# A change to a kernel

A Trainium2 kernel in Tile. Each change is traced through the code before it is run; then its result is given, and at the end why.

## The inputs

From the reference program:

~~~python
D_MODEL = 1024
BATCH = 1
SEQ = 512
DEPTH = 2
GRID_W = 64
CTX_LEN = 256
MLA_HEADS = 8
MLA_Q_RANK = 256
MLA_KV_RANK = 128
MLA_NOPE = 64
MLA_ROPE = 32
MLA_V = 64
MLA_QK = MLA_NOPE + MLA_ROPE
MLA_W = MLA_HEADS * MLA_V
SWA_HEADS = 8
SWA_KV_HEADS = 2
SWA_DIM = 64
SWA_W = SWA_HEADS * SWA_DIM
WINDOW = 128
DIFF_HEADS = 4
DIFF_DIM = 64
DIFF_W = DIFF_HEADS * 2 * DIFF_DIM
D_FF = 4 * D_MODEL
N_MOD = 6
Q_BLOCK = 128
ROPE_BASE = 10000.0
EPS = 1e-6
NEG_INF = -1e30
MLA_SCALE = MLA_QK ** -0.5
SWA_SCALE = SWA_DIM ** -0.5
DIFF_SCALE = DIFF_DIM ** -0.5
IN_SPLITS = (MLA_Q_RANK, MLA_KV_RANK, MLA_ROPE,
             SWA_HEADS * SWA_DIM, SWA_KV_HEADS * SWA_DIM, SWA_KV_HEADS * SWA_DIM,
             DIFF_W, DIFF_W, DIFF_W,
             D_MODEL, D_MODEL, D_MODEL)
IN_COLS = sum(IN_SPLITS)
kernel_name = "hybrid_dit_mla_swa_diff_prefix"
~~~

The reference program's inputs, by name, type and shape:

~~~text
x: float32 [1, 512, 1024]
c: float32 [1, 1024]
ctx: float32 [1, 256, 1024]
c_ctx: float32 [1024]
w_mod: float32 [2, 1024, 6144]
b_mod: float32 [2, 6144]
g_norm_attn: float32 [2, 1024]
g_norm_mlp: float32 [2, 1024]
w_in: float32 [2, 1024, 5792]
g_q_lora: float32 [2, 256]
w_uq: float32 [2, 256, 768]
g_kv_lora: float32 [2, 128]
w_ukv: float32 [2, 128, 1024]
g_mla_q: float32 [2, 96]
g_mla_k: float32 [2, 96]
w_up_mla: float32 [2, 512, 1024]
g_swa_q: float32 [2, 64]
g_swa_k: float32 [2, 64]
swa_sink: float32 [2, 8]
w_up_swa: float32 [2, 512, 1024]
g_diff_q: float32 [2, 64]
g_diff_k: float32 [2, 64]
lambda_q1: float32 [2, 64]
lambda_k1: float32 [2, 64]
lambda_q2: float32 [2, 64]
lambda_k2: float32 [2, 64]
g_diff_sub: float32 [2, 128]
w_up_diff: float32 [2, 512, 1024]
w_o: float32 [2, 1024, 1024]
w_mlp_in: float32 [2, 1024, 4096]
w_mlp_out: float32 [2, 4096, 1024]
~~~

## The kernel

This version passes the check below. Parts that the changes do not touch are left out, as marked.

~~~python
import math
import numpy as np
import concourse.bass as bass
from concourse import mybir
F32 = mybir.dt.float32
F32R = mybir.dt.float32r
I32 = mybir.dt.int32
BF16 = mybir.dt.bfloat16
AF = mybir.ActivationFunctionType
ALU = mybir.AluOpType
AX = mybir.AxisListType.X
D = 1024
KT = 8
LAT = 512
CTX = 256
T = LAT + CTX
NT = 6
DEPTH = 2
EPS = 1e-6
NEG = -1e30
MLA_SCALE = 96 ** -0.5
HD_SCALE = 64 ** -0.5
C_QLAT, C_KVLAT, C_KPE, C_SQ, C_SK, C_SV, C_DQ, C_DK, C_DV, C_G = (
# ... lines 24 to 26 left out
V_MQ, V_MK, V_SQ, V_SK, V_DQ, V_DK, V_SINK, V_L = 0, 96, 192, 256, 320, 384, 448, 456
NV = 456 + 256
P_GA, P_GM, P_BM, P_GQ, P_GKV, P_GS = 0, 8, 16, 64, 66, 67
NP_ = 68
K_ID, K_O1024, K_O128, K_COS, K_SIN, K_COSM, K_SINM, K_MA, K_MB = (
    0, 128, 130, 258, 386, 514, 578, 642, 1282)
NK = 1282 + 512
def _consts():
# ... lines 35 to 41 left out
    for rot, kc, ks in ((64, K_COS, K_SIN), (32, K_COSM, K_SINM)):
        half = rot // 2
        fr = (np.float32(10000.0) ** (-np.arange(0, half, 2, dtype=np.float32) / np.float32(half))).astype(np.float32)
        a = np.concatenate([row[:, None] * fr, col[:, None] * fr], axis=1).astype(np.float32)
        n = half
        k[:, kc:kc + 4 * n] = np.cos(a).reshape(4, 128, n).transpose(1, 0, 2).reshape(128, 4 * n)
        k[:, ks:ks + 4 * n] = np.sin(a).reshape(4, 128, n).transpose(1, 0, 2).reshape(128, 4 * n)
    i = np.arange(128)[:, None]
    j = np.arange(128)[None, :]
    left = np.where(i <= j, 0.0, NEG)
    right = np.where(j <= i, 0.0, NEG)
# ... lines 53 to 73 left out
    def rows(a):
        return a.reshape(DEPTH, KT, 128, -1)
# ... lines 76 to 96 left out
    o["wmo"] = f(a.reshape(DEPTH, 8, 4, 128, 1024))
    o["vb"] = f(np.concatenate([
        g["g_mla_q"][:, qp], g["g_mla_k"][:, qp], g["g_swa_q"][:, PERM64], g["g_swa_k"][:, PERM64],
        g["g_diff_q"][:, PERM64], g["g_diff_k"][:, PERM64], g["swa_sink"],
        g["lambda_q1"], g["lambda_k1"], g["lambda_q2"], g["lambda_k2"]], axis=1))
    pv = np.concatenate([
        g["g_norm_attn"].reshape(DEPTH, 8, 128), g["g_norm_mlp"].reshape(DEPTH, 8, 128),
        g["b_mod"].reshape(DEPTH, 48, 128), g["g_q_lora"].reshape(DEPTH, 2, 128),
        g["g_kv_lora"].reshape(DEPTH, 1, 128), g["g_diff_sub"].reshape(DEPTH, 1, 128)], axis=1)
    o["vp"] = f(pv.transpose(0, 2, 1))
    o["kc"] = _consts()
    return o
class Build:
    def __init__(self, tc, ins, out):
        self.tc = tc
        self.nc = tc.nc
        self.ins = ins
        self.out = out
        self.n = 0
        self.mq = []
        self.gains = {}
        self.F1, self.WD, self.WC = 0.5, 2.0, 0.4
        self.px = 0
    def nm(self, s):
        self.n += 1
        return f"{s}{self.n}"
    def S(self, name, dt=F32):
        return self.sp.tile([128, 768], dt, tag="S", bufs=self.NS, name=self.nm(name))
    def Dt(self, name, dt=F32):
        return self.ph.tile([128, 1536], dt, tag="D", bufs=self.ND, name=self.nm(name))
    def R(self, name, dt=F32):
        return self.ph.tile([128, 768], dt, tag="R", bufs=self.NR, name=self.nm(name))
    def tiny(self, name, n=32):
        return self.sp.tile([128, n], F32, tag=f"t{n}", bufs=2 if n == 64 else 8, name=self.nm(name))
    def psS(self, name):
        return self.pp.tile([128, 1024], F32, tag="S", bufs=2, name=self.nm(name))
    def psx(self, name):
        self.px += 1
        if self.px % 3 == 0:
            return self.psS(name)[:, 0:512]
        return self.psm(name) if self.px % 3 == 1 else self.psd(name)
    def psm(self, name):
        return self.pp.tile([128, 512], F32, tag="m", bufs=2, name=self.nm(name))
    def psd(self, name):
        return self.pp.tile([128, 512], F32, tag="d", bufs=2, name=self.nm(name))
    def psb(self, name):
        self.px += 1
        return self.psm(name) if self.px % 2 else self.psd(name)
    def piece(self, src, n=1024):
        nc = self.nc
        raw = self.sp.tile([128, 1024], F32, tag="wr", bufs=self.WR, name=self.nm("wr"))
        nc.sync.dma_start(raw[:, :n], src)
        hi = self.sp.tile([128, 1024], F32R, tag="wh", bufs=self.WH, name=self.nm("wh"))
        nc.scalar.activation(out=hi[:, :n], in_=raw[:, :n], func=AF.Copy)
        lo = self.sp.tile([128, 1024], F32R, tag="wl", bufs=self.WH, name=self.nm("wl"))
        nc.gpsimd.tensor_tensor(out=lo[:, :n], in0=raw[:, :n], in1=hi[:, :n].bitcast(F32), op=ALU.subtract)
        return hi, lo
    def mm3(self, out, ah, al, bh, bl, start, stop):
        mm = self.nc.tensor.matmul
        mm(out, lhsT=ah, rhs=bh, start=start, stop=False)
        mm(out, lhsT=ah, rhs=bl, start=False, stop=False)
        mm(out, lhsT=al, rhs=bh, start=False, stop=stop)
    def dense(self, ps, w, x, c):
        for _ in self.dense_steps(ps, w, x, c):
            pass
    def dense_steps(self, ps, w, x, c):
        n = len(w)
        mm = self.nc.tensor.matmul
        for i, ((wh, wl), (xh, xl)) in enumerate(zip(w, x)):
            mm(ps, lhsT=wh, rhs=xh[:, c], start=i == 0, stop=False)
            mm(ps, lhsT=wh, rhs=xl[:, c], start=False, stop=False)
            mm(ps, lhsT=wl, rhs=xh[:, c], start=False, stop=i == n - 1)
            yield
    def split_sb(self, src, n=768):
        nc = self.nc
        hi, lo = self.S("sh", F32R), self.S("sl", F32R)
        nc.scalar.activation(out=hi[:, :n], in_=src[:, :n], func=AF.Copy)
        nc.vector.tensor_tensor(out=lo[:, :n], in0=src[:, :n], in1=hi[:, :n].bitcast(F32), op=ALU.subtract)
        return hi, lo
    def mod_start(self, kinds):
        nc = self.nc
        self.ms = {}
        for s in (0, 1):
            self.ms[s] = self.ph.tile([128, 1024], F32, tag=f"silu{s}", bufs=1, name=self.nm("silu"))
            nc.sync.dma_start(self.ms[s], self.silu[s].partition_broadcast(128))
        self.mq = [(l, kd, j, ss) for l, kd, ss in kinds for j in range(8)]
    def mod_step(self, n):
        nc = self.nc
        for _ in range(n):
# ... lines 186 to 189 left out
            raw = self.ph.tile([128, 1024], F32, tag="wm", bufs=self.NM, name=self.nm("wm"))
            nc.sync.dma_start(raw, self.ins["wmod"][l, jt])
            for s in streams:
                dump = self.ph.tile([128, 1024], BF16, tag="dump", bufs=1, name=self.nm("dump"))
# ... lines 194 to 201 left out
    def mod_pe(self, w, ks, ps):
        for i, k in enumerate(ks):
            for g in range(4):
                self.nc.tensor.matmul(ps[32 * g:32 * g + 32, 0:128], lhsT=self.sl[:, k, :],
                                      rhs=w[:, i * 512 + g * 128:i * 512 + g * 128 + 128], start=k == 0, stop=k == KT - 1,
                                      tile_position=(0, 32 * g))
    def mod_out(self, ps, pt):
        e = self.ph.tile([128, 128], F32, tag="me", bufs=2, name=self.nm("me"))
        self.nc.scalar.activation(out=e, in_=ps[:, 0:128], func=AF.Copy)
        self.nc.tensor.transpose(pt, e, self.ident)
        return pt.rearrange("p (g r) -> p g r", r=32)
    def mod_first(self, q):
        nc = self.nc
        w = self.ph.tile([128, 4096], F32, tag="wm0", bufs=3, name=self.nm("wm0"))
        nc.sync.dma_start(w, self.ins["wm0"][q])
        ps = self.psm("pm")
        self.mod_pe(w, range(KT), ps)
        yield
        v = self.mod_out(ps, self.psm("pmt")[:, 0:128]).rearrange("p (a j) r -> p a j r", a=2)
        c = slice(2 * q, 2 * q + 2)
        for s in range(2):
# ... lines 223 to 225 left out
    def mod_units(self, n):
        nc = self.nc
        for _ in range(n):
# ... lines 229 to 232 left out
            w = self.ph.tile([128, 1024], F32, tag="wm", bufs=self.NM, name=self.nm("wm"))
# ... lines 234 to 243 left out
    def first_norm(self, x, h):
        nc = self.nc
        acc = self.S("acc0")
        for k in range(KT):
            self.add_square(acc, x[k], k, slice(0, 768), self.P("sq"), nc.vector)
        with self.tc.manual_schedule(engines={mybir.EngineType.PE}):
            return self.first_products(x, h, acc)
    def first_products(self, x, h, acc):
        nc = self.nc
        dg = self.rows_rsq(acc, NT, self.kc[:, K_O1024:K_O1024 + 2])
        r = self.ph.tile([128, 768], F32, tag="rb", bufs=1, name="rb")
        for _ in self.mod_first(0):
            pass
        for c in (slice(0, 512), slice(512, 768)):
            ps = self.psm("nr")[:, :c.stop - c.start]
            nc.tensor.matmul(ps, lhsT=self.kc[:, K_O128:K_O128 + 128], rhs=dg[:, c], start=True, stop=True)
            nc.scalar.activation(out=r[:, c], in_=ps, func=AF.Copy)
        w = self.wpieces([self.ins["wb"][0, 0, i] for i in range(2)], 4, 256)
        out = []
        for _ in range(2):
            t = self.psS("pq")
            out += [t[:, 0:256], t[:, 512:768]]
        out += [self.psd("pq")[:, 0:256] for _ in range(2)]
        for q in range(4):
            nxt = self.mod_first(q + 1) if q < 3 else iter(())
            for k in (2 * q, 2 * q + 1):
                next(nxt, None)
                t = self.P("nt")
                for s, c in enumerate((slice(0, 512), slice(512, 768))):
# ... lines 273 to 283 left out
    def norm_gain(self, l, which, s, k=None):
        nc = self.nc
        key = (l, which, s)
        if key not in self.gains:
            self.gains[key] = self.kp.tile([128, 8], F32, name=self.nm("A"))
            c = slice(0, 8)
        elif k is None:
            return self.gains[key]
        if k is not None:
            if k % 2:
                return self.gains[key]
# ... lines 295 to 297 left out
        nc.vector.scalar_tensor_tensor(out=a[:, c], in0=self.mod[l][s][:, kd * 8 + c.start:kd * 8 + c.stop], scalar=1.0,
                                       in1=self.vp[l][:, pg + c.start:pg + c.stop], op0=ALU.add, op1=ALU.mult)
        nc.vector.tensor_scalar(out=a[:, c], in0=a[:, c], scalar1=128.0, scalar2=None, op0=ALU.mult)
        return a
    def add_square(self, acc, x, j, c, sq, eng):
        nc = self.nc
        if j == 0:
            nc.scalar.activation(out=acc[:, c], in_=x[:, c], func=AF.Square)
            return
        nc.scalar.activation(out=sq[:, c], in_=x[:, c], func=AF.Square)
        eng.tensor_tensor(out=acc[:, c], in0=acc[:, c], in1=sq[:, c], op=ALU.add)
    def rows_rsq(self, sq, nt, ones):
        nc = self.nc
        st = self.psm("st")
        for t in range(nt):
            nc.tensor.matmul(st[:, 2 * t:2 * t + 2], lhsT=sq[:, t * 128:t * 128 + 128], rhs=ones, start=True, stop=True)
        r = self.rsq_small(st[:, 0:2 * nt].rearrange("p (t o) -> p t o", o=2)[:, :, 0], nt, 1.0)
        dg = self.P("dg")
        nc.vector.tensor_tensor(out=dg[:, :nt * 128].rearrange("p (t q) -> p t q", t=nt),
                                in0=self.ident.unsqueeze(1).to_broadcast([128, nt, 128]),
                                in1=r.unsqueeze(2).to_broadcast([128, nt, 128]), op=ALU.mult)
        return dg
    def rows_bcast(self, dg, nt, name):
        nc = self.nc
        ps = self.psS(name)
        for c0 in range(0, nt * 128, 512):
            c = slice(c0, min(c0 + 512, nt * 128))
            nc.tensor.matmul(ps[:, c], lhsT=self.kc[:, K_O128:K_O128 + 128], rhs=dg[:, c], start=True, stop=True)
        return ps
    def norm_apply(self, acc, x, h, c, gain, shift, hold):
# ... lines 328 to 331 left out
        for k in range(KT):
            if hold and k >= KT - self.NM:
                t = self.ph.tile([128, 1024], F32, tag="wm", bufs=self.NM, name=self.nm("nt"))
# ... lines 335 to 354 left out
    def sumsq(self, raw, m, d):
        nc = self.nc
        sq = self.Dt("sqs")
        ss = self.tiny("ss")[:, :m]
        nc.scalar.activation(out=sq[:, :m * d], in_=raw, func=AF.Square)
        nc.vector.tensor_reduce(out=ss, in_=sq[:, :m * d].rearrange("p (m d) -> p m d", d=d), axis=AX, op=ALU.add)
        return ss
    def scale_rows(self, raw, r, m, d):
        v = raw.rearrange("p (m d) -> p m d", d=d)
        self.nc.vector.tensor_tensor(out=v, in0=v, in1=r.unsqueeze(2).to_broadcast([128, m, d]), op=ALU.mult)
# ... lines 365 to 377 left out
    def wpieces(self, aps, per, n):
        r = []
        for ap in aps:
            hi, lo = self.piece(ap, per * n)
            r += [(hi[:, q * n:(q + 1) * n], lo[:, q * n:(q + 1) * n]) for q in range(per)]
        return r
# ... lines 384 to 400 left out
    def phase1(self, l, h, nq, pre):
        nc, ins = self.nc, self.ins
        NQ = nq * 128
        vb = self.vb[l]
        qt = list(range(nq))
        at = list(range(6))
# ... lines 407 to 409 left out
        gsc = self.ph.tile([128, 128], F32, tag="gsc", bufs=1, name=self.nm("gsc"))
# ... lines 411 to 415 left out
        tt = [self.ph.tile([128, 1024], F32, tag="tab", bufs=2, name=self.nm("tab")) for _ in range(2)]
        for ti, (nm_, g) in enumerate(gains.items()):
            t = tt[ti // 2][:, ti % 2 * 512:ti % 2 * 512 + 512]
            C = t[:, 0:256].rearrange("p (t d) -> p t d", t=4)
# ... lines 420 to 430 left out
        mg = self.ph.tile([128, 96], F32, tag="mg", bufs=1, name=self.nm("mg"))
# ... lines 432 to 435 left out
        t = self.ph.tile([128, 512], F32, tag="tabm", bufs=1, name=self.nm("tabm"))
        mt = {}
        for i, (nm_, g) in enumerate((("q", vb[:, V_MQ + 64:V_MQ + 96]), ("k", mg[:, 64:96]))):
            C = t[:, i * 256:i * 256 + 128].rearrange("p (t d) -> p t d", t=4)
# ... lines 440 to 450 left out
        def dram(n, w):
            return dr.tile([128, w], F32, name=self.nm(n))
        rq = self.Dt("rq")
        def evq(i, ps):
            nc.scalar.activation(out=rq[:, i * 256:i * 256 + 256], in_=ps[:, 0:256], func=AF.Copy)
        if l == 0:
            for i in qt:
                evq(i, pre[i])
        else:
            w = self.wpieces([ins["wb"][l, 0, i] for i in range(2)], 4, 256)
            self.bproj(h, w, 256, qt, evq)
            pre()
        rkv, rsk, rsv = self.S("rkv"), self.S("rsk"), self.S("rsv")
        rpe = self.ph.tile([128, 192], F32, tag="rpe", bufs=2, name=self.nm("rpe"))
        def ev(i, ps):
            nc.scalar.activation(out=rkv[:, i * 128:i * 128 + 128], in_=ps[:, 0:128], func=AF.Copy)
            nc.scalar.activation(out=rpe[:, i * 32:i * 32 + 32], in_=ps[:, 128:160], func=AF.Copy)
            nc.scalar.activation(out=rsk[:, i * 128:i * 128 + 128], in_=ps[:, 160:288], func=AF.Copy)
            nc.scalar.activation(out=rsv[:, i * 128:i * 128 + 128], in_=ps[:, 288:416], func=AF.Copy)
        self.bproj(h, self.wpieces([ins["wkvs"][l, i] for i in range(4)], 2, 416), 416, at, ev)
        sc["vs"] = dram("vs", 768)
        nc.sync.dma_start(sc["vs"], rsv)
        def lora(raw, kts, nt, gcol):
# ... lines 474 to 478 left out
            for k in range(kts):
                hi, lo = self.S("lh", F32R), self.S("ll", F32R)
                for t0 in range(0, nt, 4):
                    tn = min(4, nt - t0)
                    ps = self.psS("pt")
                    for q in range(tn):
                        o = (t0 + q) * w + k * 128
                        nc.tensor.transpose(ps[:, q * 128:q * 128 + 128], raw[:, o:o + 128], self.ident)
                    c = slice(t0 * 128, (t0 + tn) * 128)
                    g = self.vp[l][:, gcol + k:gcol + k + 1]
                    nc.scalar.activation(out=hi[:, c], in_=ps[:, :tn * 128], func=AF.Copy, scale=g)
                    nc.vector.scalar_tensor_tensor(out=lo[:, c], in0=ps[:, :tn * 128], scalar=g,
                                                   in1=hi[:, c].bitcast(F32), op0=ALU.mult, op1=ALU.subtract)
# ... lines 492 to 499 left out
        sspe = self.ph.tile([128, 8], F32, tag="sspe", bufs=1, name=self.nm("sspe"))
        nc.vector.tensor_copy(sspe[:, 0:6], self.sumsq(rpe, 6, 32))
        kpr = self.ph.tile([128, 192], F32, tag="rpe", bufs=2, name=self.nm("kpr"))
# ... lines 503 to 513 left out
        def chunk256(ci, tiles):
            w = self.wpieces([ins["wb"][l, ci, i] for i in range(2)], 4, 256)
            raw = self.Dt("raw")
            nt = len(tiles)
            v = raw[:, :256 * nt].rearrange("p (a t d) -> p a t d", a=2, t=nt)
            def e(i, ps):
                nc.scalar.activation(out=v[:, :, i, :], in_=ps[:, 0:256].rearrange("p (a d) -> p a d", a=2),
                                     func=AF.Copy)
            self.bproj(h, w, 256, tiles, e)
            return raw
        def qk_chunk(ci, tiles, kind, key):
            raw = chunk256(ci, tiles)
            nt = len(tiles)
            m = 4 * nt
            f = raw[:, :m * 64]
            ss = self.sumsq(f, m, 64)
            self.rope_pairs(f, 2, nt, tabs[kind], gains[kind])
            self.scale_rows(f, self.rsq_small(ss, m, 64), m, 64)
            for a in range(2):
                d = dram(key, nt * 128)
                nc.sync.dma_start(d, raw[:, a * nt * 128:(a + 1) * nt * 128])
                sc.setdefault(key, []).append(d)
        qT = lora(rq, 2, nq, P_GQ)
        kw, kwl = self.piece(ins["wukv"][l])
        def ukv(ci):
            raw = self.Dt("rawkv")
            v = raw.rearrange("p (a t d) -> p a t d", a=2, t=6)
            def e(i, ps):
                nc.scalar.activation(out=v[:, :, i, :], in_=ps[:, 0:256].rearrange("p (a d) -> p a d", a=2),
                                     func=AF.Copy)
            cs = slice(ci * 256, ci * 256 + 256)
            self.bproj(kvT, [(kw[:, cs], kwl[:, cs])], 256, at, e)
# ... lines 546 to 571 left out
        def uq(ci):
            wh, wl = self.piece(ins["wuq"][l, ci], 768)
            rl = self.Dt("rl")
            rc = self.S("rc") if nq > 4 else None
            lv = rl.rearrange("p (h t d) -> p h t d", h=4, t=4)
            cv = rc.rearrange("p (h t d) -> p h t d", h=4, t=2) if nq > 4 else None
            def e(i, ps):
                o = lv[:, :, i, :] if i < 4 else cv[:, :, i - 4, :]
                nc.scalar.activation(out=o, in_=ps[:, 0:384].rearrange("p (h d) -> p h d", h=4), func=AF.Copy)
            self.bproj(qT, [(wh[:, k * 384:k * 384 + 384], wl[:, k * 384:k * 384 + 384]) for k in range(2)], 384, qt, e)
            ss = self.sumsq(rl, 16, 96)
# ... lines 583 to 591 left out
            if nq > 4:
                r = self.rsq_small(self.sumsq(rc, 8, 96), 8, 96)
                self.scale_rows(rc, r, 8, 96)
                pe = rc.rearrange("p (m d) -> p m d", d=96)[:, :, 64:96]
                nc.vector.tensor_tensor(out=pe, in0=pe, in1=vb[:, V_MQ + 64:V_MQ + 96].unsqueeze(1)
                                        .to_broadcast([128, 8, 32]), op=ALU.mult)
            for hh in range(4):
                d = dram("qm", NQ // 128 * 96)
                nc.sync.dma_start(d[:, 0:384], rl[:, hh * 384:hh * 384 + 384])
                if nq > 4:
                    nc.sync.dma_start(d[:, 384:576], rc[:, hh * 192:hh * 192 + 192])
                sc.setdefault("qm", []).append(d)
        def dvc(ci):
            raw = chunk256(ci, at)
            for a in range(2):
                d = dram("vd", 768)
                nc.sync.dma_start(d, raw[:, a * 768:a * 768 + 768])
                sc.setdefault("vd", []).append(d)
        for f in (
                lambda: qk_chunk(1, qt, "sq", "qs"), lambda: ukv(0), lambda: qk_chunk(5, at, "dk", "kd"), lambda: uq(0),
                lambda: dvc(7), lambda: ukv(2), lambda: qk_chunk(6, at, "dk", "kd"), lambda: ukv(1),
                lambda: qk_chunk(2, qt, "sq", "qs"), lambda: uq(1), lambda: dvc(8), lambda: ukv(3),
                lambda: qk_chunk(3, qt, "dq", "qd"), lambda: qk_chunk(4, qt, "dq", "qd")):
            f()
            if l == 0:
                self.mod_units(2)
        return sc
    def transp(self, tok, w, nt, evac):
        for t0 in range(0, nt, 4):
            tn = min(4, nt - t0)
            ps = self.psm("tp")
            for q in range(tn):
                o = (t0 + q) * w
                self.nc.tensor.transpose(ps[:w, q * 128:q * 128 + 128], tok[:, o:o + w], self.ident)
            evac(ps[:, :tn * 128], slice(t0 * 128, (t0 + tn) * 128))
            yield
    def load(self, d, n):
        t = self.ph.tile([128, 768], F32, tag="ld", bufs=self.NL, name=self.nm("ld"))
        self.nc.sync.dma_start(t[:, :n], d)
        return t
    def split_T(self, tok, w, nt):
        nc = self.nc
        hi, lo = self.S("th", F32R), self.S("tl", F32R)
        def ev(ps, c):
            nc.scalar.activation(out=hi[:w, c], in_=ps[:w], func=AF.Copy)
            nc.vector.tensor_tensor(out=lo[:w, c], in0=ps[:w], in1=hi[:w, c].bitcast(F32), op=ALU.subtract)
        return (hi, lo), self.transp(tok, w, nt, ev)
    def q_pair(self, tok, nt):
        nc = self.nc
        q0, q1 = self.R("q0", F32R), self.R("q1", F32R)
        def ev(ps, c):
            nc.scalar.activation(out=q0[0:64, c], in_=ps[0:64], func=AF.Copy)
            nc.scalar.activation(out=q1[64:128, c], in_=ps[64:128], func=AF.Copy)
            nc.vector.tensor_tensor(out=q0[64:128, c], in0=ps[0:64], in1=q0[0:64, c].bitcast(F32), op=ALU.subtract)
            nc.vector.tensor_tensor(out=q1[0:64, c], in0=ps[64:128], in1=q1[64:128, c].bitcast(F32), op=ALU.subtract)
        return (q0, q1), self.transp(tok, 128, nt, ev)
    def k_pair(self, tok):
        nc = self.nc
        r = []
        kk = [(self.S("kh", F32R), self.S("kl", F32R)) for _ in range(2)]
        def ev(ps, c):
            for i in range(2):
                a, b = slice(i * 64, i * 64 + 64), slice(64 - i * 64, 128 - i * 64)
                kh, kl = kk[i]
                nc.scalar.activation(out=kh[a, c], in_=ps[a], func=AF.Copy)
                nc.vector.tensor_tensor(out=kl[a, c], in0=ps[a], in1=kh[a, c].bitcast(F32), op=ALU.subtract)
                nc.scalar.activation(out=kh[b, c], in_=kh[a, c].bitcast(F32), func=AF.Copy)
                nc.vector.tensor_copy(kl[b, c], kl[a, c].bitcast(F32))
        return kk, self.transp(tok, 128, 6, ev)
    def v_heads(self, tok):
        nc = self.nc
        r = []
        tv = tok.rearrange("p (t d) -> p t d", t=6)
        for i in range(2):
            v = self.R("vv", F32R)
            vv = v.rearrange("p (t d) -> p t d", t=6)
            s = tv[:, :, i * 64:i * 64 + 64]
            nc.scalar.activation(out=vv[:, :, 0:64], in_=s, func=AF.Copy)
            nc.gpsimd.tensor_tensor(out=vv[:, :, 64:128], in0=s, in1=vv[:, :, 0:64].bitcast(F32), op=ALU.subtract)
            r.append(v)
        return r
    def P(self, name):
        return self.ph.tile([128, 768], F32, tag="P", bufs=self.NPB, name=self.nm(name))
    def p_transpose(self, p, kts, PT, q2):
# ... lines 676 to 679 left out
        while i < len(kts):
            n = 1
            while i + n < len(kts) and n < 4 and kts[i + n][0] == kts[i][0] + n:
                n += 1
            ps = self.psm("pT")
            for q in range(n):
                o = kts[i + q][1]
                nc.tensor.transpose(ps[:, q * 128:q * 128 + 128], p[:, o:o + 128], self.ident)
            k0 = kts[i][0]
            pv = ps[:, :n * 128].rearrange("p (k q) -> p k q", k=n)
            nc.scalar.activation(out=hv[:, k0:k0 + n, qs], in_=pv, func=AF.Copy)
            nc.vector.tensor_tensor(out=lv[:, k0:k0 + n, qs], in0=pv, in1=hv[:, k0:k0 + n, qs].bitcast(F32),
                                    op=ALU.subtract)
            i += n
    def pv2(self, v, PT, kts, y, rows, c):
        nc = self.nc
        ps = self.psm("o")
        hv, lv = (t.rearrange("p (k q) -> p k q", k=6) for t in PT)
        n = len(kts)
        for i, k in enumerate(kts):
            st = v[:, k * 128:k * 128 + 128]
            nc.tensor.matmul(ps[:, :256], lhsT=st, rhs=hv[:, k], start=i == 0, stop=False)
            nc.tensor.matmul(ps[:, :256], lhsT=st, rhs=lv[:, k], start=False, stop=i == n - 1)
        tmp = self.ph.tile([64, 256], F32, tag="ot", bufs=2, name=self.nm("ot"))
        nc.scalar.activation(out=tmp, in_=ps[64:128, :256], func=AF.Copy)
        nc.vector.tensor_tensor(out=y[rows, c], in0=ps[0:64, :256], in1=tmp, op=ALU.add)
    def mla_scores(self, ps, q, k, qs, ks):
        for a, b, s, e in ((0, 0, True, False), (0, 1, False, False), (1, 0, False, True)):
            self.nc.tensor.matmul(ps, lhsT=q[a][0:96, qs], rhs=k[b][0:96, ks], start=s, stop=e)
    def pair_scores(self, ps, q, k, qs, ks):
        self.nc.tensor.matmul(ps, lhsT=q[:, qs], rhs=k[0][:, ks], start=True, stop=False)
        self.nc.tensor.matmul(ps, lhsT=q[:, qs], rhs=k[1][:, ks], start=False, stop=True)
    def scores(self, fn, q, k, i, lat):
        ps = self.psS("s")
        qs = slice(i * 128, i * 128 + 128)
        if lat:
            fn(ps[:, lat[2]:512], q, k, qs, slice(lat[0], lat[1]))
        fn(ps[:, 512:768], q, k, qs, slice(512, 768))
        return ps
    def exp_rows(self, s, cs, mneg):
        nc = self.nc
        p = self.P("p")
        sm = self.tiny("sm", 2)
        nc.scalar.activation(out=p[:, cs], in_=s, func=AF.Exp, bias=mneg, accum_out=sm[:, 0:1])
        return p, sm
    def softmax_plain(self, ps, c0):
        nc = self.nc
        m = self.tiny("m", 2)
        cs = slice(c0, 768)
        nc.vector.tensor_reduce(out=m[:, 0:1], in_=ps[:, cs], axis=AX, op=ALU.max, negate=True)
        p, sm = self.exp_rows(ps[:, cs], cs, m[:, 0:1])
        nc.vector.reciprocal(sm[:, 1:2], sm[:, 0:1])
        return p, sm
    def scale_p(self, p, cs, s):
        self.nc.vector.tensor_scalar(out=p[:, cs], in0=p[:, cs], scalar1=s, scalar2=None, op0=ALU.mult)
    LATK = [(0, 0), (1, 128), (2, 256), (3, 384)]
    CTXK = [(4, 512), (5, 640)]
    def PT(self):
        return self.Dt("pth", F32R), self.Dt("ptl", F32R)
    def mla_job(self, sc, hd, nq, st):
        J = {}
        def prep():
            if hd % 2 == 0:
                st["v"] = self.v_heads(self.load(sc["vm"][hd // 2], 768))
                st["y"] = self.ytile()
            J["v"], J["y"] = st["v"][hd % 2], st["y"]
            J["q"], g = self.split_T(self.load(sc["qm"][hd], nq * 96), 96, nq)
            yield from g
            J["k"], g = self.split_T(self.load(sc["km"][hd], 576), 96, 6)
            yield from g
        def unit(i):
            lat = i < 4
            kts = (self.LATK if lat else []) + self.CTXK
            c0 = kts[0][1]
            def front():
                ps = self.scores(self.mla_scores, J["q"], J["k"], i, (0, 512, 0) if lat else None)
                p, sm = self.softmax_plain(ps, c0)
                self.scale_p(p, slice(c0, 768), sm[:, 1:2])
                J[i] = p
            def back():
                if i % 2 == 0:
                    J["PT"] = self.PT()
                self.p_transpose(J.pop(i), kts, J["PT"], i % 2)
                return J["PT"]
            def end(PT):
                r = (hd % 2) * 64
                self.pv2(J["v"], PT, [kt[0] for kt in kts], J["y"], slice(r, r + 64), slice(i // 2 * 256, i // 2 * 256 + 256))
            return front, back, end
        return prep, [unit(i) for i in range(nq)], (lambda: iter([self.spill_y(J["y"], nq * 128)])) if hd % 2 else None
    def swa_job(self, l, sc, hd, nq, st):
        nc = self.nc
        J = {}
        sink = self.sink[l][:, hd:hd + 1]
        def prep():
            if hd == 0:
                st["sv"] = self.v_heads(self.load(sc["vs"], 768))
                st["sk"], g = self.k_pair(self.load(sc["ks"], 768))
                yield from g
            if hd % 2 == 0:
                st["y"] = self.ytile()
                st["sq"], g = self.q_pair(self.load(sc["qs"][hd // 2], nq * 128), nq)
                yield from g
            J["q"], J["y"] = st["sq"][hd % 2], st["y"]
            J["k"], J["v"] = st["sk"][hd // 4], st["sv"][hd // 4]
        def unit(b):
            lat = b < 4
            if lat:
# ... lines 787 to 791 left out
                kts = [(b0 + i, c0 + 128 * i) for i in range(w)] + self.CTXK
                msk = (K_MA + 128 if b == 0 else K_MA) if b < 3 else K_MB
            else:
                c0 = 512
                kts = self.CTXK
# ... lines 797 to 799 left out
            def front():
                ps = self.scores(self.pair_scores, J["q"], J["k"], b, (b0 * 128, b1 * 128 + 128, c0) if lat else None)
                m = self.tiny("m", 4)
                sm = self.tiny("sm", 2)
                p = self.P("ps")
                src = p if lat else ps
                if lat:
                    nc.vector.tensor_tensor_reduce(out=p[:, cs], in0=ps[:, cs], in1=self.kc[:, msk:msk + n], op0=ALU.add,
                                                   op1=ALU.max, scale=1.0, scalar=sink, accum_out=m[:, 0:1])
                    nc.vector.tensor_scalar(out=m[:, 1:2], in0=m[:, 0:1], scalar1=-1.0, scalar2=None, op0=ALU.mult)
                else:
                    nc.vector.tensor_reduce(out=m[:, 0:1], in_=ps[:, cs], axis=AX, op=ALU.max)
                    nc.vector.tensor_scalar(out=m[:, 1:2], in0=m[:, 0:1], scalar1=sink, scalar2=-1.0, op0=ALU.max,
# ... lines 813 to 819 left out
            def back():
                if b % 2 == 0:
                    J["PT"] = self.PT()
                PT = J["PT"]
                for u in union:
                    if u not in [kt[0] for kt in kts]:
                        for t in PT:
                            nc.gpsimd.memset(t.bitcast(F32)[:, u * 256 + b % 2 * 128:u * 256 + b % 2 * 128 + 128], 0.0)
                self.p_transpose(J.pop(b), kts, PT, b % 2)
                return PT
            def end(PT):
                r = (hd % 2) * 64
                self.pv2(J["v"], PT, union, J["y"], slice(r, r + 64), slice(b // 2 * 256, b // 2 * 256 + 256))
            return front, back, end
        return prep, [unit(i) for i in range(nq)], (lambda: iter([self.spill_y(J["y"], nq * 128)])) if hd % 2 else None
    def diff_job(self, l, sc, hd, nq):
        nc = self.nc
        J = {}
        def prep():
            J["q"], g = self.q_pair(self.load(sc["qd"][hd], nq * 128), nq)
            yield from g
            J["k"], g = self.k_pair(self.load(sc["kd"][hd], 768))
            yield from g
            vt = self.load(sc["vd"][hd], 768)
            vh, vl = self.R("vh", F32R), self.R("vl", F32R)
            nc.scalar.activation(out=vh, in_=vt, func=AF.Copy)
            nc.gpsimd.tensor_tensor(out=vl, in0=vt, in1=vh.bitcast(F32), op=ALU.subtract)
            J["v"] = (vh, vl)
            J["y"] = self.ytile()
        def unit(i):
            lat = i < 4
            kts = (self.LATK if lat else []) + self.CTXK
            c0 = kts[0][1]
            cs = slice(c0, 768)
            def front():
                e = []
                for mp in range(2):
                    ps = self.scores(self.pair_scores, J["q"][mp], J["k"][mp], i, (0, 512, 0) if lat else None)
                    e.append(self.softmax_plain(ps, c0))
                (p1, s1), (p2, s2) = e
                nc.vector.tensor_tensor(out=s2[:, 0:1], in0=s2[:, 1:2], in1=self.lam[l], op=ALU.mult)
                self.scale_p(p2, cs, s2[:, 0:1])
                nc.vector.scalar_tensor_tensor(out=p1[:, cs], in0=p1[:, cs], scalar=s1[:, 1:2], in1=p2[:, cs],
                                               op0=ALU.mult, op1=ALU.subtract)
                J[i] = p1
            def back():
                if i % 2 == 0:
                    J["PT"] = self.PT()
                self.p_transpose(J.pop(i), kts, J["PT"], i % 2)
                return J["PT"]
            def end(PT):
                ps = self.psm("o")
                hv, lv = (t.rearrange("p (k q) -> p k q", k=6) for t in PT)
                vh, vl = J["v"]
                n = len(kts)
                for q, (kt, _) in enumerate(kts):
                    c = slice(kt * 128, kt * 128 + 128)
                    self.mm3(ps[:, :256], vh[:, c], vl[:, c], hv[:, kt], lv[:, kt], q == 0, q == n - 1)
                nc.scalar.activation(out=J["y"][:, i // 2 * 256:i // 2 * 256 + 256], in_=ps[:, :256], func=AF.Copy)
            return front, back, end
        def fin():
            yield from self.subnorm(l, J["y"], nq * 128)
            yield self.spill_y(J["y"], nq * 128)
        return prep, [unit(i) for i in range(nq)], fin
    def ytile(self):
        return self.ph.tile([128, 768], F32, tag="y", bufs=2, name=self.nm("y"))
    def subnorm(self, l, y, n):
        nc = self.nc
        sq = self.P("sq")
        nc.scalar.activation(out=sq[:, :n], in_=y[:, :n], func=AF.Square)
        dg = self.rows_rsq(sq, n // 128, self.kc[:, K_O128:K_O128 + 2])
        yield
        ps = self.rows_bcast(dg, n // 128, "sn")
        nc.vector.scalar_tensor_tensor(out=y[:, :n], in0=y[:, :n], scalar=self.gsub[l], in1=ps[:, :n], op0=ALU.mult,
                                       op1=ALU.mult)
    def gate_steps(self, l, h, nq, gates):
        nc = self.nc
        n = nq * 128
        for j in range(24):
            hi, lo = self.piece(self.ins["wg"][l, j])
            w = [(hi[:, k * 128:k * 128 + 128], lo[:, k * 128:k * 128 + 128]) for k in range(KT)]
            t = self.ph.tile([128, 768], F32, tag="gt", bufs=self.NG, name=self.nm("gt"))
            for c in self.cuts(nq):
                w_ = c.stop - c.start
                ps = self.psd("g")[:, :w_]
                for _ in self.dense_steps(ps, w, h, c):
                    yield w_ * 3 / 2.4e3
                nc.scalar.activation(out=t[:, c], in_=ps, func=AF.Tanh, scale=0.5)
            d = self.dr.tile([128, n], F32, name=self.nm("gd"))
            nc.scalar.dma_start(d, t[:, :n])
            gates.append(d)
    def spill_y(self, y, n):
        d = self.dr.tile([128, n], F32, name=self.nm("yd"))
        self.nc.sync.dma_start(d, y[:, :n])
        return d
    def phase2(self, l, h, sc, nq):
        st = {}
        jobs = [self.mla_job(sc, i, nq, st) for i in range(8)]
        jobs += [self.swa_job(l, sc, i, nq, st) for i in range(8)]
        jobs += [self.diff_job(l, sc, i, nq) for i in range(4)]
        units = [(ji, i) for ji, jb in enumerate(jobs) for i in range(nq)]
        ys, gates = [], []
        gen = self.gate_steps(l, h, nq, gates)
        cut = self.cuts(nq)
        total = sum((c.stop - c.start) for c in cut) * 24 * 24 / 2.4e3
        wt = [(self.WD if ji >= 16 else 1.0) * (1.0 if i < 4 else self.WC) for ji, i in units]
        rate = total / sum(wt)
        state = {"due": 0.0}
        def fill(t):
            state["due"] += t
            while state["due"] > 0:
                r = next(gen, None)
                if r is None:
                    return
                state["due"] -= r
        pend, late = [], []
        def flush():
            while pend:
                pend.pop(0)()
        def prep(g):
            return next(g, "end") != "end"
        for _ in jobs[0][0]():
            pass
        LAG = 1
        g = None
        for u in range(len(units) + LAG + 1):
            if u < len(units):
                ji, i = units[u]
                if i == 0 and g is not None:
                    while prep(g):
                        pass
# ... lines 951 to 956 left out
            else:
                ji, i = units[v]
                if g is not None:
                    prep(g)
                    if nq < 6:
# ... lines 962 to 964 left out
                PT = jobs[ji][1][i][1]()
                if i % 2:
                    end = jobs[ji][1][i][2]
                    def fn(end=end, PT=PT, ji=ji, last=i == nq - 1):
                        end(PT)
                        if last and jobs[ji][2]:
                            late.append([2, jobs[ji][2]()])
# ... lines 972 to 975 left out
            for q in list(late):
                q[0] -= 1
                if q[0] <= 0 or v >= len(units):
                    for y in q[1]:
                        if y is not None:
                            ys.append(y)
                            late.remove(q)
                        elif v < len(units):
                            break
        flush()
        fill(1e9)
        return ys, gates
    def merge(self, l, br, ys, gates, m, nq, psum):
        nc = self.nc
        n = nq * 128
        mh = []
        yh = [self.split_sb(self.load(ys[br * 4 + i], n), n) for i in range(4)]
        for jp in range(4):
            hi, lo = self.piece(self.ins["wup"][l, br, jp])
            for j2 in range(2):
                j = jp * 2 + j2
                o = j2 * 512
                w = [(hi[:, o + k * 128:o + k * 128 + 128], lo[:, o + k * 128:o + k * 128 + 128]) for k in range(4)]
                t = self.ph.tile([128, 768], F32, tag="gt", bufs=self.NG, name=self.nm("tl"))
                nc.sync.dma_start(t[:, :n], gates[br * 8 + j])
                if br == 0:
                    m[j] = self.S("m")
                dst = m[j] if br == 0 else t
                self.mod_step(1)
                for c in self.cuts(nq):
                    ps = psum("up")[:, :c.stop - c.start]
                    self.dense(ps, w, yh, c)
                    nc.vector.scalar_tensor_tensor(out=dst[:, c], in0=t[:, c], scalar=1.0, in1=ps,
                                                   op0=ALU.add, op1=ALU.mult)
                if br:
                    nc.gpsimd.tensor_tensor(out=m[j][:, :n], in0=m[j][:, :n], in1=t[:, :n], op=ALU.add)
                if br == 2:
                    a, b = self.R("mh", F32R), self.R("ml", F32R)
                    nc.scalar.activation(out=a[:, :n], in_=m[j][:, :n], func=AF.Copy, scale=0.5)
                    nc.vector.scalar_tensor_tensor(out=b[:, :n], in0=m[j][:, :n], scalar=0.5,
                                                   in1=a[:, :n].bitcast(F32), op0=ALU.mult, op1=ALU.subtract)
                    mh.append((a, b))
        return mh
    def cuts(self, nq):
        return [slice(0, 512)] + ([slice(512, 768)] if nq > 4 else [])
    def halves(self, nq):
        return [slice(0, 512), slice(512, 768)] if nq > 4 else [slice(0, 256), slice(256, 512)]
    def stream(self, c):
        return 1 if c.start >= 512 else 0
    def resid(self, l, kd, ps, x, j, c):
        g = self.mod[l][self.stream(c)][:, kd * 8 + j:kd * 8 + j + 1]
        self.nc.vector.scalar_tensor_tensor(out=x[j][:, c], in0=ps, scalar=g, in1=x[j][:, c], op0=ALU.mult, op1=ALU.add)
    def out_proj(self, l, mh, x, nq, done):
        hv = self.halves(nq)
        acc = self.S("acc")
        LASTN = 4
        w = {}
        def ld(j):
            hi, lo = self.piece(self.ins["wo"][l, j])
            return [(hi[:, k * 128:k * 128 + 128], lo[:, k * 128:k * 128 + 128]) for k in range(KT)]
        def one(j, c):
            ps = self.psx("wo")[:, :c.stop - c.start]
            self.dense(ps, w[j], mh, c)
            self.resid(l, 2, ps, x, j, c)
            sq = self.ph.tile([128, 768], F32, tag="gt", bufs=self.NG, name=self.nm("sq"))
            self.add_square(acc, x[j], j, c, sq, self.nc.vector if j >= 8 - LASTN else self.nc.gpsimd)
        for j in range(8 - LASTN):
            w[j] = ld(j)
# ... lines 1044 to 1053 left out
    def mlp(self, l, h, x, nq, pre, fin, done):
        nc = self.nc
        hv, cut = self.halves(nq), self.cuts(nq)
        U = {}
        def one_up(w, a, b, c):
            n = c.stop - c.start
            r, u = self.P("r")[:, :n], self.P("u")[:, :n]
            ps = self.psx("mi")[:, :n]
            self.dense(ps, w, h, c)
            nc.scalar.activation(out=r, in_=ps, func=AF.Relu)
            nc.scalar.activation(out=a[:, c], in_=r, func=AF.Square)
            nc.gpsimd.tensor_tensor(out=u, in0=r, in1=r, op=ALU.mult)
            nc.vector.tensor_tensor(out=b[:, c], in0=u, in1=a[:, c].bitcast(F32), op=ALU.subtract)
# ... lines 1067 to 1082 left out
        def down(g):
            ws = []
            def one(j, c):
                ps = self.psx("mo")[:, :c.stop - c.start]
                self.dense(ps, ws[j], U[g], c)
                self.resid(l, 5, ps, x, j, c)
                if g == 7:
                    fin(j, c)
# ... lines 1091 to 1107 left out
            if g < 7:
                up(g + 1)
            if g == 0:
                self.mod_step(8)
            down(g)
            self.mod_step(10)
        return lambda: done(hv[1])
    def build(self):
        tc, nc, ins = self.tc, self.nc, self.ins
        import contextlib
        with contextlib.ExitStack() as es:
            self.kp = es.enter_context(tc.tile_pool(name="kp", bufs=1))
            self.sp = es.enter_context(tc.tile_pool(name="sp", bufs=1))
            self.pp = es.enter_context(tc.tile_pool(name="pp", bufs=1, space=bass.MemoryType.PSUM))
            self.dr = es.enter_context(tc.tile_pool(name="dr", bufs=1, space=bass.MemoryType.DRAM))
            self.NS, self.WR, self.WH = 25, 2, 4
            kp = self.kp
            self.kc = kp.tile([128, NK], F32, name="kc")
            self.ident = self.kc[:, K_ID:K_ID + 128]
            self.vp, self.vb, self.mod, self.modr, self.lam, self.gsub, self.sink = [], [], [], [], [], [], []
            for l in range(DEPTH):
                self.vp.append(kp.tile([128, NP_], F32, name=f"vp{l}"))
                self.mod.append([kp.tile([128, 48], F32, name=f"mod{l}{s}") for s in range(2)])
                self.modr.append([kp.tile([128, 48], F32, name=f"modr{l}{s}") for s in range(2)])
            nc.scalar.preload_act_table_set("exp_and_others")
            cp, ct = self.tiny("cp", 64)[:, 0:16], self.tiny("cq", 64)[:, 0:16]
            nc.sync.dma_start(cp, ins["cp"])
            nc.scalar.activation(out=ct, in_=cp, func=AF.Tanh, scale=0.5)
            sl = self.sl = kp.tile([128, KT, 32], F32, name="sl")
            nc.vector.memset(sl, 0.0)
            nc.vector.scalar_tensor_tensor(out=sl[:, :, 0:2], in0=ct.rearrange("p (k s) -> p k s", s=2), scalar=1.0,
                                           in1=cp.rearrange("p (k s) -> p k s", s=2), op0=ALU.add, op1=ALU.mult)
            nc.sync.dma_start(self.kc[:, 0:K_COS], ins["kc"][:, 0:K_COS])
            nc.sync.dma_start(self.vp[0], ins["vp"][0])
            x = []
            for k in range(KT):
                t = self.S("x")
                nc.sync.dma_start(t, ins["xT"][k])
                x.append(t)
            xd = [ins["xT"][k] for k in range(KT)]
            with self.phase("p0", NPB=3):
                h = self.norm_tiles()
                qps = self.first_norm(x, h)
            nc.sync.dma_start(self.kc[:, K_COS:NK], ins["kc"][:, K_COS:NK])
            nc.sync.dma_start(self.vp[1], ins["vp"][1])
            for l in range(DEPTH):
                nq = 6 if l < DEPTH - 1 else 4
                n = nq * 128
                with self.phase("p1", ND=5, NPB=3, NM=2):
                    self.layer_consts(l)
                    if l == 0:
                        self.mu = 0
                    sc = self.phase1(l, h, nq, qps if l == 0 else pre)
                m = [None] * 8
                with self.phase("p2", ND=4, NPB=4, NL=2, NR=8, NG=2):
                    ys, gates = self.phase2(l, h, sc, nq)
                    self.merge(l, 0, ys, gates, m, nq, self.psd)
                with self.phase("p3", NR=16, NPB=2, NL=2, NG=4, NM=1):
                    self.merge(l, 1, ys, gates, m, nq, self.psx)
                    mh = self.merge(l, 2, ys, gates, m, nq, self.psx)
                    if l == 0:
                        self.silu = []
                        for s in range(2):
                            cb, t = (self.tiny(q, 64)[:, 0:8] for q in ("cb", "ct"))
                            nc.sync.dma_start(cb, ins["cc"][s].rearrange("(p q) -> p q", q=8))
                            nc.scalar.activation(out=t, in_=cb, func=AF.Tanh, scale=0.5)
                            nc.vector.scalar_tensor_tensor(out=t, in0=t, scalar=1.0, in1=cb, op0=ALU.add, op1=ALU.mult)
                            d = self.dr.tile([1024], F32, name=f"silu{s}")
                            nc.sync.dma_start(d.rearrange("(p q) -> p q", q=8), t)
                            self.silu.append(d)
                    x = []
                    for k in range(KT):
                        t = self.S("x")
                        nc.sync.dma_start(t[:, :n], xd[k][:, :n])
                        x.append(t)
                    h2 = self.norm_tiles()
                    pre = self.out_proj(l, mh, x, nq, lambda acc, c: self.norm(l, 1, x, acc, h2, c, l == 0 and c.start > 0))
                with self.phase("p4", NR=16, NPB=3, NM=2):
                    if l == 0:
                        self.mod_start([(0, 5, (0, 1)), (1, 1, (0, 1)), (1, 0, (0, 1))]
                                       + [(1, kd, (0,)) for kd in (2, 4, 3, 5)])
                        acc = self.S("acc1")
                        hn = self.norm_tiles()
                        xd = [self.dr.tile([128, 512], F32, name=self.nm("xd")) for _ in range(KT)]
                        def fin(j, c):
                            sq = self.ph.tile([128, 1024], F32, tag="wm", bufs=self.NM, name=self.nm("sq"))
                            self.add_square(acc, x[j], j, c, sq, nc.vector)
                            if c.start == 0:
                                nc.sync.dma_start(xd[j], x[j][:, 0:512])
                        def done(c):
                            self.norm(1, 0, x, acc, hn, c)
                    else:
                        def fin(j, c):
                            nc.sync.dma_start(self.out[j][:, c], x[j][:, c])
                        def done(c):
                            pass
# ... lines 1204 to 1206 left out
    def phase(self, name, **kw):
        import contextlib
        @contextlib.contextmanager
        def cm():
            for a, b in kw.items():
                setattr(self, a, b)
            with self.tc.tile_pool(name=self.nm(name), bufs=1, reuse_waits="tile") as p:
                self.ph = p
                yield
        return cm()
    def norm_tiles(self):
        return [(self.S("hh", F32R), self.S("hl", F32R)) for _ in range(KT)]
    def norm(self, l, which, x, acc, h, c, hold=False):
        s = self.stream(c)
        o = 24 * which
        self.norm_apply(acc, x, h, c, self.norm_gain(l, which, s), self.mod[l][s][:, o:o + 8], hold)
    def layer_consts(self, l):
        nc = self.nc
        lam_init = 0.8 - 0.6 * math.exp(-0.3 * l)
        vb = self.ph.tile([128, NV], F32, tag="vb", bufs=1, name=f"vb{l}")
        nc.sync.dma_start(vb, self.ins["vb"][l].partition_broadcast(128))
        self.vb.append(vb)
        sk = self.kp.tile([128, 8], F32, name=f"sink{l}")
        nc.vector.tensor_copy(sk, vb[:, V_SINK:V_SINK + 8])
        self.sink.append(sk)
        lt = self.kp.tile([128, 4], F32, name=f"lt{l}")
# ... lines 1233 to 1240 left out
        nc.vector.tensor_scalar(out=lt[:, 3:4], in0=self.vp[l][:, P_GS:P_GS + 1], scalar1=128.0 * (1.0 - lam_init),
                                scalar2=None, op0=ALU.mult)
        self.lam.append(lt[:, 0:1])
        self.gsub.append(lt[:, 3:4])
_OUT = (KT, 128, LAT)
def emit(nc, arrays):
    import concourse.tile as tile
    ins = {n: nc.dram_tensor(f"in_{n}", a.shape, F32, kind="ExternalInput").ap() for n, a in arrays.items()}
    out = nc.dram_tensor("out_0_dram", _OUT, F32, kind="ExternalOutput").ap()
    with tile.TileContext(nc) as tc:
        Build(tc, ins, out).build()
def kernel(**inputs):
    import concourse.bacc as bacc
    from concourse.bass_utils import run_bass_kernel_spmd
    arrays = _layout(inputs)
    nc = bacc.Bacc("TRN2", target_bir_lowering=False, num_devices=1)
    emit(nc, arrays)
    r = run_bass_kernel_spmd(nc, [{f"in_{n}": a for n, a in arrays.items()}], core_ids=[0])
    o = np.asarray(r.results[0]["out_0_dram"])
    return np.ascontiguousarray(o.reshape(D, LAT).T)[None]
~~~

## The check

Each version is built for the chip and then run in the instruction-level simulator with its race detector on. The run must end, and the outputs must be finite and agree with the reference within bounds. A version can fail by a data race, a semaphore race, a deadlock, NaN or inf, wrong values, a read of memory that it has not written, or a refusal by the build. The simulator fills memory that was never written with NaN and refuses most reads of bytes that still belong to an earlier tile. Tile gives a tile its slot at its first write; tiles of one tag take their slots in the order in which the code first writes them, while other ready work may be reordered; a deadlock over slots is found when the kernel is built.

## Change 1, to the kernel above

~~~diff
--- before.py
+++ after.py
@@ -134,14 +134,14 @@
         self.px += 1
         if self.px % 3 == 0:
             return self.psS(name)[:, 0:512]
-        return self.psm(name) if self.px % 3 == 1 else self.psd(name)
+        return self.psm(name)
     def psm(self, name):
-        return self.pp.tile([128, 512], F32, tag="m", bufs=2, name=self.nm(name))
+        return self.pp.tile([128, 512], F32, tag="m", bufs=3, name=self.nm(name))
     def psd(self, name):
-        return self.pp.tile([128, 512], F32, tag="d", bufs=2, name=self.nm(name))
+        return self.pp.tile([128, 512], F32, tag="d", bufs=1, name=self.nm(name))
     def psb(self, name):
         self.px += 1
-        return self.psm(name) if self.px % 2 else self.psd(name)
+        return self.psm(name) if self.px % 4 else self.psd(name)
     def piece(self, src, n=1024):
         nc = self.nc
         raw = self.sp.tile([128, 1024], F32, tag="wr", bufs=self.WR, name=self.nm("wr"))
@@ -905,6 +905,7 @@
                 for _ in self.dense_steps(ps, w, h, c):
                     yield w_ * 3 / 2.4e3
                 nc.scalar.activation(out=t[:, c], in_=ps, func=AF.Tanh, scale=0.5)
+                yield None
             d = self.dr.tile([128, n], F32, name=self.nm("gd"))
             nc.scalar.dma_start(d, t[:, :n])
             gates.append(d)
@@ -1161,7 +1162,7 @@
                 m = [None] * 8
                 with self.phase("p2", ND=4, NPB=4, NL=2, NR=8, NG=2):
                     ys, gates = self.phase2(l, h, sc, nq)
-                    self.merge(l, 0, ys, gates, m, nq, self.psd)
+                    self.merge(l, 0, ys, gates, m, nq, self.psx)
                 with self.phase("p3", NR=16, NPB=2, NL=2, NG=4, NM=1):
                     self.merge(l, 1, ys, gates, m, nq, self.psx)
                     mh = self.merge(l, 2, ys, gates, m, nq, self.psx)
~~~

### Trace

1. The diff, in order:
   - `psx`: the non-S choice is now always `psm`.
   - `psm`: PSUM tag "m" goes from 2 to 3 slots.
   - `psd`: PSUM tag "d" goes from 2 slots to 1.
   - `psb`: three of four calls use `psm`, the fourth `psd`.
   - `gate_steps`: a `yield None` after each cut's Tanh.
   - `build`: merge of branch 0 takes `self.psx` instead of `self.psd`.

2. PSUM space. Tag "S" holds 2 tiles of 4096 bytes per partition, so 4 banks. Tag "m" holds 3 banks and tag "d" 1. The sum is 8 banks, 16 KiB, exactly what the Trainium skill gives for PSUM. Space fits.

3. `psx` and the branch 0 merge. Each `ps` is written by `dense` and read once by `scalar_tensor_tensor` on VectorE, or by the residual or Relu. VectorE and ScalarE may read PSUM. `psS(name)[:, 0:512]` gives one bank, and a cut of 512 fp32 fits it. In merge every tile is finished before the next is requested, so no two must stay open together.

4. `psb`: the counter picks "d" at multiples of 4. Its caller `bproj` is left out, so how many of its tiles stay open is not shown. Nothing is concluded there.

5. The remaining direct users of `psd` are `gate_steps` and `first_products`. In `gate_steps` one accumulator is filled by 24 matmuls for a cut, then read by Tanh, then dropped. With one slot the next cut's first matmul waits for that Tanh. The Tanh waits only for earlier work, so that closes.

6. In `first_products` the outputs are built as two `psS` tiles cut into halves (0:256 and 512:768), giving `out[0]` to `out[3]`, then `out += [self.psd("pq")[:, 0:256] for _ in range(2)]`, giving `out[4]` and `out[5]`. These are two distinct tiles of tag "d". Formerly they took slots 0 and 1. Now both need slot 0.

7. Who releases `out[4]`? It is returned as `qps`, passed as `pre`, and read in phase1 by `evq(i, pre[i])` for i = 0..5. So tile 4 holds the slot until `evq(4)`, after its last accumulating matmul. Can `out[5]` still be written later? The body at the matmuls is left out, but the frame is printed: `for q in range(4)` with `for k in (2 * q, 2 * q + 1)` outside, and the weights come from `wpieces(..., 4, 256)` over two pieces, eight k tiles.
   - First trip, k=0: normalized `h[0]` feeds the six token tiles. `out[4]` takes slot 0 at its first matmul. `out[5]` is next and has no slot.
   - Middle trip, k=3: `out[4]` must receive another product.
   - Last trip, k=7: `out[4]` gets its final product. Only then can `evq(4)` run.
   
   The first write to `out[5]` waits for the release of `out[4]`. That waits for `evq(4)`, which waits for the k=7 matmul into `out[4]`. The call runs under `manual_schedule(engines={mybir.EngineType.PE})`, so PE keeps the written order, where the k=0 matmul into `out[5]` stands before the k=7 one. The cycle is closed. The exact inner order is left out.

8. The `yield None`. `fill` has `r = next(gen, None)` and `if r is None: return`, so a None looks like exhaustion. Does `fill(1e9)` still finish the generator? It now stops at the first None. For nq=6, costs per j are 8 × 0.64 + 8 × 0.32 = 7.68, total 184.32; the weights sum to 115.2, so rate = 1.6. For nq=4 total is 122.88, weights 96, rate 1.28. If the left-out calls add exactly the total, the last numeric yield brings `due` to about zero. The final fill then reaches Tanh and the None and returns, and `gates.append(d)` for j=23 is skipped. Branch 2 would then index `gates[23]` in a 23-entry list, a Python IndexError during tracing. If rounding leaves `due` slightly positive, or the unseen calls add more, the earlier fill eats the None and the list is complete. The calls at 951 to 956 and 962 to 964 are left out, so this fault is possible, not settled.

9. Weighing. The gate list fault, if it occurs, would stop construction before slot scheduling, but it hangs on unseen fill calls and rounding. The one-slot "d" tag with two accumulators live together is shown by the printed allocation, the k loop, PE's written order under `manual_schedule`, and the six `evq` reads, and does not depend on scheduling freedom. The forecast is a slot deadlock found when the kernel is built, at the first write of `out[5]`.

Verdict before the run: it deadlocks (chance of passing: 3 in 100).

### Result

The version deadlocked.

~~~text
DeadlockException: Deadlock detected!
Tile pq57_235 (needed by I-299, InstMatmult from kernel.py::156) is waiting for a slot of tag 'd' of pool 'pp' (bufs=1); all of that tag's slots are held by pq56_234.
Tile wr146_969 (needed by I-970, InstDMACopy from kernel.py::148) is waiting for a slot of tag 'wr' of pool 'sp' (bufs=2); all of that tag's slots are held by wr102_664, wr99_658.
Tile wh100_660 (needed by I-661, InstActivation from kernel.py::150) is waiting for a slot of tag 'wh' of pool 'sp' (bufs=4); all of that tag's slots are held by wh49_222, wh52_228, wh94_648, wh97_654.
If the tiles on a line above must be live at the same time, raise bufs= for their tag or give some of them another tag.
  line 1258, in kernel: emit(nc, arrays)
  line 1251, in emit: with tile.TileContext(nc) as tc:
~~~

## Trying a fix

Steps 6 and 7 found it: `pq56_234`, `out[4]`, holds the one slot of tag 'd', and `pq57_235`, `out[5]`, needs it at I-299. The pair needs two slots; with 'm' at 3, one member can go there. Step 8's unfinished generator is mended too.

~~~diff
--- before.py
+++ after.py
@@ -264,5 +264,5 @@
             t = self.psS("pq")
             out += [t[:, 0:256], t[:, 512:768]]
-        out += [self.psd("pq")[:, 0:256] for _ in range(2)]
+        out += [self.psm("pq")[:, 0:256], self.psd("pq")[:, 0:256]]
         for q in range(4):
             nxt = self.mod_first(q + 1) if q < 3 else iter(())
@@ -985,5 +985,6 @@
                             break
         flush()
-        fill(1e9)
+        for _ in gen:
+            pass
         return ys, gates
     def merge(self, l, br, ys, gates, m, nq, psum):
~~~

Six accumulators now fit: four halves in tag S, one tile in m and one in d. Tag m keeps two slots for `pm` and `pmt`, as before the change, and PSUM stays at 8 banks. Draining `gen` directly completes all 24 gates whatever `None` it yields. The remaining risk is a left-out user, likely `bproj`, holding several tiles; four consecutive `psb` calls still reach four slots, three m and one d. Chance of passing: 87 in 100.

The patched version passed the check.

The run confirms that one accumulator in tag 'm' and one in 'd' end the deadlock; the patched version was not run on a chip. The patch cures the fault and keeps the three and one slots. Its price is an 'm' slot held until that tile's `evq`. "Step 8's unfinished generator" was a possible fault, shown by no run; no run tested the `for _ in gen:` hunk alone.

## Why change 1 failed

The rule comes from the settled behaviour of Tile: a tile takes its slot at its first write and keeps it until its last accessor is done, so tiles whose accumulations are interleaved through one loop, on an engine kept in the written order by `manual_schedule`, each need a slot. Halves of one tile share its slot, as the four accumulators in tag S do. The line `out += [self.psd("pq")[:, 0:256] for _ in range(2)]` stands in the original kernel too, protected there by `bufs=2` on tag "d".

On a chip. The build stops while the instructions are being ordered, so no program exists and nothing reaches a chip.

The trace in hindsight. The forecast was right, and by the real cause. Steps 6 and 7 decided it, and both hold.

Step 7 rested on a left-out inner matmul order, which it said. The message supports the order it assumed. Step 4 left `bproj` open; the patched version passes with `psb` as the change wrote it, so its tiles raise no fault there.

Step 8 raised a second possible fault, the `yield None` read as exhaustion. The exception comes from the `with tile.TileContext(nc) as tc:` line and no IndexError is shown, so tracing likely completed. The patched version keeps the `yield None` but drains `gen` directly at the end, so the effect of the None under `fill(1e9)` was not isolated by a run.

To carry over. When a change lowers `bufs` of a tag, in PSUM or SBUF, list every place that needs several tiles of that tag live at once, such as the accumulators of one loop, including direct callers far from the edited helper. Compare that count with the new slots, since a memory total that still fits says nothing about it.
